# A change to a kernel

A Trainium2 kernel in Tile. Each change is traced through the code before it is run; then its result is given, and at the end why.

## The inputs

From the reference program:

~~~python
D_MODEL = 1024
BATCH = 1
SEQ = 512
DEPTH = 2
MIX_WIDTH = D_MODEL
CONV_CH = MIX_WIDTH // 2
CONV_GROUPS = 8
CONV_K = 31
DIFF_WIDTH = MIX_WIDTH - CONV_CH
HEAD_DIM = 64
N_DIFF_HEADS = DIFF_WIDTH // (2 * HEAD_DIM)
D_FF = 2816
NUM_BUCKETS = 32
MAX_DISTANCE = 128
BLOCK_Q = 128
EPS = 1e-6
IN_COLS = 2 * CONV_CH + 3 * DIFF_WIDTH
kernel_name = "hybrid_conformer_conv_diffattn_macaron"
_drawn_inputs = setup_inputs
def setup_inputs(seed: int = 0) -> dict:
    key = jax.random.key(seed)
    ks = jax.random.split(key, 24)
    f32 = jnp.float32
    def nrm(k, shape, scale):
        return jax.random.normal(k, shape, f32) * scale
    def gain(k, shape):
        return 1.0 + 0.02 * jax.random.normal(k, shape, f32)
    L = DEPTH
    return {
        "x": jax.random.normal(ks[0], (BATCH, SEQ, D_MODEL), f32),
        "rel_bias": nrm(ks[1], (NUM_BUCKETS, N_DIFF_HEADS), 0.5),
        "ffn1_norm": gain(ks[2], (L, D_MODEL)),
        "ffn1_w_gate": nrm(ks[3], (L, D_MODEL, D_FF), D_MODEL ** -0.5),
        "ffn1_w_up": nrm(ks[4], (L, D_MODEL, D_FF), D_MODEL ** -0.5),
        "ffn1_w_down": nrm(ks[5], (L, D_FF, D_MODEL), D_FF ** -0.5),
        "mix_norm": gain(ks[6], (L, D_MODEL)),
        "w_in": nrm(ks[7], (L, D_MODEL, IN_COLS), D_MODEL ** -0.5),
        "conv_w": nrm(ks[8], (L, CONV_K, CONV_CH), CONV_K ** -0.5),
        "conv_b": nrm(ks[9], (L, CONV_CH), 0.02),
        "conv_norm": gain(ks[10], (L, CONV_CH)),
        "q_norm": gain(ks[11], (L, HEAD_DIM)),
        "k_norm": gain(ks[12], (L, HEAD_DIM)),
        "lambda_q1": nrm(ks[13], (L, HEAD_DIM), 0.1),
        "lambda_k1": nrm(ks[14], (L, HEAD_DIM), 0.1),
        "lambda_q2": nrm(ks[15], (L, HEAD_DIM), 0.1),
        "lambda_k2": nrm(ks[16], (L, HEAD_DIM), 0.1),
        "subln_norm": gain(ks[17], (L, 2 * HEAD_DIM)),
        "w_out": nrm(ks[18], (L, MIX_WIDTH, D_MODEL), MIX_WIDTH ** -0.5),
        "ffn2_norm": gain(ks[19], (L, D_MODEL)),
        "ffn2_w_gate": nrm(ks[20], (L, D_MODEL, D_FF), D_MODEL ** -0.5),
        "ffn2_w_up": nrm(ks[21], (L, D_MODEL, D_FF), D_MODEL ** -0.5),
        "ffn2_w_down": nrm(ks[22], (L, D_FF, D_MODEL), D_FF ** -0.5),
    }
def setup_inputs(seed=0):
    import zlib
    import numpy as np
    out = dict(_drawn_inputs(seed))
    spreads = {}
    factors = {'ffn1_norm': 4.381,
     'conv_norm': 16.654,
     'q_norm': 5.292,
     'k_norm': 6.567,
     'lambda_q1': 2.735,
     'subln_norm': 15.885,
     'ffn2_norm': 6.408}
    for name, (base, spread) in spreads.items():
        noise = np.random.default_rng([zlib.crc32(name.encode()), seed]).standard_normal(out[name].shape)
        drawn = base * np.exp(spread * noise) if base else spread * noise
        out[name] = __import__('jax').numpy.asarray(drawn.astype(out[name].dtype))
    for name, factor in factors.items():
        out[name] = (out[name] * factor).astype(out[name].dtype)
    return out
~~~

## The kernel

This version passes the check below. Parts that the changes do not touch are left out, as marked.

~~~python
import math
from contextlib import ExitStack
import numpy as np
import concourse.bass as bass
import concourse.tile as tile
from concourse import mybir
from concourse._compat import with_exitstack
from concourse.masks import make_identity
F32 = mybir.dt.float32
F32R = mybir.dt.float32r
I32 = mybir.dt.int32
AF = mybir.ActivationFunctionType
ALU = mybir.AluOpType
AX = mybir.AxisListType
P = 128
DEPTH = 2
SEQ = 512
DM = 1024
KT = DM // P
NT = SEQ // P
DFF = 2816
FT = DFF // P
HALF = FT // 2
CC = 512
CT = CC // P
TAPS = 31
PAD = TAPS - 1
HEADS = 4
HD = 64
VD = 2 * HD
NBUCKET = 32
MAXDIST = 128
EPS = 1e-6
MASK = -1e30
RLEN = 640
STATS_AT = 5
HS = SEQ // 2
PARTS = ((0, 6), (6, 8), (14, 8))
PLAIN = PARTS[0][1]
SPACE = 392
POOL_TAPS = (TAPS, 0, 0, 10)
_COLS = [
    ("ffn1_norm", KT), ("mix_norm", KT), ("ffn2_norm", KT), ("conv_w", CT * TAPS),
    ("conv_b", CT), ("conv_norm", CT), ("q_norm", 1), ("k_norm", 1), ("subln_norm", 1),
]
_AT, NPAR = {}, 0
for _n, _w in _COLS:
    _AT[_n] = NPAR
    NPAR += _w
def lambda_init(layer):
    return 0.8 - 0.6 * math.exp(-0.3 * layer)
@with_exitstack
def trunk(ctx: ExitStack, tc: tile.TileContext, xt, par, lamv, relb, onehot,
          gu1, dn1, wag, wqkv, wout, gu2, dn2, out):
    nc = tc.nc
    V, S, G, T = nc.vector, nc.scalar, nc.gpsimd, nc.tensor
    const = ctx.enter_context(tc.tile_pool(name="const", bufs=1))
    small = ctx.enter_context(tc.tile_pool(name="small", bufs=2))
    act = ctx.enter_context(tc.tile_pool(name="act", bufs=1))
    wp = ctx.enter_context(tc.tile_pool(name="wp", bufs=1))
    tmp = ctx.enter_context(tc.tile_pool(name="tmp", bufs=2))
    psum = ctx.enter_context(tc.tile_pool(name="psum", bufs=1, space=bass.MemoryType.PSUM))
    dram = ctx.enter_context(tc.tile_pool(name="dram", bufs=1, space=bass.MemoryType.DRAM))
    def f32(ap):
        return ap.bitcast(F32)
    BANKS = {"mm": 2, "sc": 2, "po": 2, "tp": 1, "y": 1}
    def bank(tag, name):
        return psum.tile([P, 512], F32, tag=tag, name=name, bufs=BANKS[tag])
    RING = {"wraw": 5, "whi": 4, "wlo": 4, "wraw2": 2, "whi2": 2, "wlo2": 2}
    def ring(tag, n=1024):
        dt = F32 if "raw" in tag else F32R
        return wp.tile([P, n], dt, tag=tag, name=tag, bufs=RING[tag])
    def parts_of(raw, hi, lo, eng=None):
        S.activation(hi, raw, AF.Copy)
        (eng or V).tensor_tensor(out=lo, in0=raw, in1=f32(hi), op=ALU.subtract)
    def chunk(src, eng=None):
        raw, hi, lo = ring("wraw"), ring("whi"), ring("wlo")
        nc.sync.dma_start(raw, src)
        parts_of(raw, hi, lo, eng)
        return hi, lo
    def gather(src, blocks, eng=None):
        raw, hi, lo = ring("wraw"), ring("whi"), ring("wlo")
        n = 0
        while n < len(blocks):
            (half, b), w = blocks[n], 1
            while (b + w) % 8 and n + w < len(blocks) and blocks[n + w] == (half, b + w):
                w += 1
            c = b % 8
            nc.sync.dma_start(raw[:, n * P : (n + w) * P], src[half, b // 8][:, c * P : (c + w) * P])
            n += w
        c = slice(0, len(blocks) * P)
        parts_of(raw[:, c], hi[:, c], lo[:, c], eng)
        return hi, lo
    def sums(g, u):
        h = slice(0, 512), slice(512, 1024)
        w = {}
        def give(name, t, n, raw):
            w[name] = tuple(p[:, h[n]] for p in t)
            parts_of(raw, *w[name])
        whole = ring("wraw")
        nc.sync.dma_start(whole, g)
        two = ring("wraw")
        nc.sync.dma_start(two[:, h[0]], g[:, h[0]])
        nc.sync.dma_start(two[:, h[1]], u[:, h[1]])
        u2 = ring("wraw2", 512)
        nc.sync.dma_start(u2, u[:, h[1]])
        nc.gpsimd.dma_start(
            two.rearrange("p (b c) -> p b c", b=2), u[:, h[0]].unsqueeze(1).broadcast_to([P, 2, 512]), accum_op=ALU.add
        )
        more = ring("wraw")
        G.tensor_tensor(more[:, h[0]], two[:, h[1]], whole[:, h[0]], op=ALU.add)
        G.tensor_tensor(more[:, h[1]], more[:, h[0]], whole[:, h[1]], op=ALU.add)
        t = ring("whi"), ring("wlo")
        parts_of(whole, *t)
        for n, name in enumerate(("g1", "g2")):
            w[name] = tuple(p[:, h[n]] for p in t)
        t = ring("whi"), ring("wlo")
        give("u2u1", t, 0, two[:, h[1]])
        give("g1u2u1", t, 1, more[:, h[0]])
        give("u2", (ring("whi2", 512), ring("wlo2", 512)), 0, u2)
        t = ring("whi"), ring("wlo")
        give("all", t, 0, more[:, h[1]])
        give("g1u1", t, 1, two[:, h[0]])
        return w
    def mm3(ps, w, x, start, stop, pin=False):
        (wh, wl), (xh, xl) = w, x
        first = T.matmul(ps, wh, xh, start=start, stop=False)
        if pin:
            tc.keep_in_program_order(first)
        T.matmul(ps, wh, xl, start=False, stop=False)
        T.matmul(ps, wl, xh, start=False, stop=stop)
    x = act.tile([P, KT, SEQ], F32, tag="x", name="x")
    acth = act.tile([P, KT, SEQ], F32R, tag="acth", name="acth")
    actl = act.tile([P, KT, SEQ], F32R, tag="actl", name="actl")
    pars = []
    for l in range(DEPTH):
        pt = const.tile([P, NPAR], F32, tag=f"par{l}", name=f"par{l}")
        pars.append(pt)
    for l in range(DEPTH):
        nc.scalar.dma_start(pars[l], par[l])
    lead = [[ring("wraw"), ring("whi"), ring("wlo")] for _ in range(4)]
    for half in range(2):
        h, kk = slice(half * 512, (half + 1) * 512), range(half * KT // 2, (half + 1) * KT // 2)
        nc.sync.dma_start(x[:, kk[0], :], xt[kk[0]])
        for n, (raw, hi, lo) in enumerate(lead):
            nc.sync.dma_start(raw[:, h], gu1[0, n // 2, n % 2][:, h])
            parts_of(raw[:, h], hi[:, h], lo[:, h])
        for k in kk[1:]:
            nc.sync.dma_start(x[:, k, :], xt[k])
    lead = [[tuple(t[1:]) for t in lead[2 * m : 2 * m + 2]] for m in range(2)]
    ident = const.tile([P, P], F32, tag="ident", name="ident")
    make_identity(nc, ident)
    ones = const.tile([P, P], F32, tag="ones", name="ones")
    G.memset(ones, 1.0)
    ones_r = const.tile([P, P + SPACE], F32R, tag="ones_r", name="ones_r")[:, :P]
    V.tensor_scalar(ones_r, ones, 1.0, None, op0=ALU.mult)
    mhalf = const.tile([P, 16], F32, tag="mhalf", name="mhalf")
    G.memset(mhalf, -0.5)
    def col(l, name, i=0):
        c = _AT[name] + i
        return pars[l][:, c : c + 1]
    def rsqrt(v, n, use=""):
        y = small.tile([P, n], F32, tag=f"rs_y{n}{use}", name="rs_y")
        G.tensor_tensor(y, v, mhalf[:, :n], op=ALU.pow)
        return y
    def rows_rstd(s, dim, use="", pin=False):
        ps = bank("y", "ps_rows")
        for j in range(NT):
            mm = T.transpose(ps[:, j * P : (j + 1) * P], s[:, j * P : (j + 1) * P], ident)
            if pin:
                tc.keep_in_program_order(mm)
        v = small.tile([P, NT], F32, tag=f"rowv{use}", name="rowv")
        V.tensor_reduce(v, ps.rearrange("p (j c) -> p j c", j=NT), axis=AX.X, op=ALU.add)
        V.tensor_scalar(v, v, 1.0 / dim, EPS, op0=ALU.mult, op1=ALU.add)
        return rsqrt(v, NT, use), v
    def spread(rc, tag, pin=False, split=False):
        parts, dt, left = [rc], F32, ones
        if split:
            hi = small.tile([P, NT], F32R, tag="rc_hi", name="rc_hi")
            V.tensor_scalar(hi, rc, 1.0, None, op0=ALU.mult)
            lo = small.tile([P, NT], F32, tag="rc_lo", name="rc_lo")
            V.tensor_tensor(lo, rc, f32(hi), op=ALU.subtract)
            parts, dt, left = [f32(hi), lo], F32R, ones_r
        ps = bank("y", "ps_spread")
        for n, part in enumerate(parts):
            dg = tmp.tile([P, NT, P], dt, tag=("diag", "sq")[n], name="diag", bufs=1 + n)
            V.tensor_tensor(
                dg, ident.unsqueeze(1).broadcast_to([P, NT, P]),
                part.unsqueeze(2).broadcast_to([P, NT, P]), op=ALU.mult,
            )
            mm = T.matmul(ps, left, dg.rearrange("p j c -> p (j c)"), start=n == 0, stop=n == len(parts) - 1)
            if pin:
                tc.keep_in_program_order(mm)
        r = act.tile([P, SEQ], F32, tag=tag, name=tag)
        S.activation(r, ps, AF.Copy)
        return r
    class Prep:
        def __init__(self, l, gain):
            self.l, self.gain = l, gain
            self.hi, self.lo = acth, actl
            self.s = tmp.tile([P, SEQ], F32, tag="ssum", name="ssum", bufs=1)
        def tile(self, k):
            g = col(self.l, self.gain, k)
            S.activation(self.hi[:, k, :], x[:, k, :], AF.Copy, scale=g)
            V.scalar_tensor_tensor(
                self.lo[:, k, :], x[:, k, :], g, f32(self.hi[:, k, :]), op0=ALU.mult, op1=ALU.subtract
            )
            if k == 0:
                S.activation(self.s, x[:, k, :], AF.Square)
            else:
                sq = tmp.tile([P, SEQ], F32, tag="sq", name="sq")
                S.activation(sq, x[:, k, :], AF.Square)
                G.tensor_tensor(self.s, self.s, sq, op=ALU.add)
        def __getitem__(self, k):
            return self.hi[:, k, :], self.lo[:, k, :]
    def wpart(w, b, n=P):
        return w[0][:, b * n : (b + 1) * n], w[1][:, b * n : (b + 1) * n]
    def products(pr, w, ps, i, pin=False):
        for k in range(KT):
            mm3(ps, wpart(w[i], k), pr[k], k == 0, k == KT - 1, pin=pin and k == 0)
    def lead_products(pr, w, ps):
        for k in range(KT):
            for n in range(2):
                for i in range(2):
                    mm3(ps[n][i], wpart(w[n][i], k), pr[k], k == 0, k == KT - 1)
        rc, v = rows_rstd(pr.s, DM)
        return rc, v, spread(rc, "rb", split=True)
    def first_products(pr, w, ps, early=False):
        if not early:
            rc, v = rows_rstd(pr.s, DM)
            r = spread(rc, "rb", split=True)
        for k in range(KT):
            if early and k == STATS_AT:
                rc, v = rows_rstd(pr.s, DM, pin=True)
            for i in range(2):
                mm3(ps[0][i], wpart(w[0][i], k), pr[k], k == 0, k == KT - 1, pin=early and k in (0, STATS_AT))
        for i in range(2):
            for k in range(KT):
                if early and i == 0 and k == STATS_AT:
                    r = spread(rc, "rb", pin=True)
                mm3(ps[1][i], wpart(w[1][i], k), pr[k], k == 0, k == KT - 1, pin=early and k in (0, STATS_AT))
        return rc, v, r
    def pair_banks(turn):
        tag = ("sc", "po", "mm")[turn % 3]
        return [bank(tag, "ps_pair") for _ in range(2)]
    class Halves:
        def __init__(self, fp, pr, r):
            self.th = fp.tile([P, 3, KT // 2, HS], F32R, tag="th", name="th")
            self.tl = fp.tile([P, 3, KT // 2, HS], F32R, tag="tl", name="tl")
            self.whole = []
            free = [(fp, tag, 1) for tag in ("hh6", "hh7", "hl6", "hl7")]
            free += [(wp, tag, 2) for tag in ("whi2", "wlo2") for _ in range(2)]
            a, b = slice(0, HS), slice(HS, SEQ)
            for j in range(KT // 2):
                for k in (j, j + KT // 2):
                    pool, tag, bufs = free.pop()
                    h = pool.tile([P, SEQ], F32, tag=tag, name="hn", bufs=bufs)
                    V.scalar_tensor_tensor(h, x[:, k, :], col(pr.l, pr.gain, k), r, op0=ALU.mult, op1=ALU.mult)
                    self.whole.append((k, h))
                (_, ha), (_, hb) = self.whole[-2:]
                t = fp.tile([P, 3, HS], F32, tag="ht", name="ht", bufs=2)
                V.tensor_tensor(t[:, 1], hb[:, b], ha[:, b], op=ALU.subtract)
                V.tensor_tensor(ha[:, b], ha[:, a], ha[:, b], op=ALU.subtract)
                V.scalar_tensor_tensor(t[:, 0], ha[:, b], -1.0, hb[:, b], op0=ALU.mult, op1=ALU.subtract)
                V.scalar_tensor_tensor(t[:, 2], t[:, 0], -1.0, hb[:, a], op0=ALU.mult, op1=ALU.subtract)
                S.activation(self.th[:, :, j, :], t, AF.Copy)
                V.tensor_tensor(self.tl[:, :, j, :], t, f32(self.th[:, :, j, :]), op=ALU.subtract)
        def settle(self):
            for k, h in self.whole:
                S.activation(acth[:, k, :], h, AF.Copy)
                V.tensor_tensor(actl[:, k, :], h, f32(acth[:, k, :]), op=ALU.subtract)
        def get(self, name):
            if name[0] == "t" and name != "t1":
                n = int(name[1]) - 2
                return lambda j: (self.th[:, n, j, :], self.tl[:, n, j, :])
            k0, c = {"b11": (0, 0), "t1": (0, HS), "b21": (KT // 2, 0), "b22": (KT // 2, HS)}[name]
            return lambda j: (acth[:, k0 + j, c : c + HS], actl[:, k0 + j, c : c + HS])
    def seven(halves, w, banks, fp, before, last):
        a, d = banks[0][:, :HS], banks[0][:, HS:]
        b, c = banks[1][:, :HS], banks[1][:, HS:]
        two = banks[1].rearrange("p (n c) -> p n c", n=2)
        keep = fp.tile([P, 4, HS], F32, tag="gn", name="keep", bufs=2)
        g = keep[:, 0::2]
        def go(ps, wt, xt, first=False):
            at = halves.get(xt)
            for j in range(KT // 2):
                (wh, wl), (xh, xl) = wpart(w[wt], j), at(j)
                for i, (l, r) in enumerate(((wh, xh), (wh, xl), (wl, xh))):
                    mm = T.matmul(ps, l, r, start=first and i == j == 0, stop=False, skip_group_check=True)
                    if i == j == 0:
                        tc.keep_in_program_order(mm)
        go(c, "u2u1", "t1", first=True)
        S.activation(keep[:, 3], c, AF.Copy)
        go(d, "u2", "t4", first=True)
        before()
        go(a, "g1", "b11")
        S.activation(keep[:, :2], banks[0].rearrange("p (n c) -> p n c", n=2), AF.Copy)
        go(b, "g2", "b21")
        if not last:
            go(c, "all", "b22")
        go(a, "g1u2u1", "t2")
        S.activation(keep[:, 2], a, AF.Copy)
        if last:
            go(c, "all", "b22")
        V.tensor_tensor(two, two, g, op=ALU.add)
        S.activation(g, two, AF.Silu)
        def rest():
            go(a, "g1u1", "t3")
            V.tensor_tensor(d, a, keep[:, 3], op=ALU.add)
            V.tensor_tensor(a, a, keep[:, 1], op=ALU.add)
            us = banks[0].rearrange("p (n c) -> p n c", n=2)
            V.scalar_tensor_tensor(us, us, -1.0, g, op0=ALU.mult, op1=ALU.mult)
            return banks[0]
        return rest
    def ffn(pr, gu, dn, after, lead=None, aside=None):
        with tc.tile_pool(name="ffn", bufs=1) as fp:
            r = halves = None
            for m0, many in PARTS:
                hh, held, late = [], [], []
                def gated(n, us):
                    hi = fp.tile([P, SEQ], F32R, tag=f"hh{n}", name="hh")
                    lo = fp.tile([P, SEQ], F32R, tag=f"hl{n}", name="hl")
                    S.activation(hi, us, AF.Copy)
                    V.tensor_tensor(lo, us, f32(hi), op=ALU.subtract)
                    hh.append((hi, lo))
                def finish():
                    if late:
                        n, rest = late.pop()
                        gated(n, rest())
                for mm in range(many):
                    m = m0 + mm
                    if m == 4 and aside:
                        aside()
                    if m >= PLAIN:
                        w = sums(gu[m, 0], gu[m, 1])
                        late.append((mm, seven(halves, w, pair_banks(m), fp, finish, mm == many - 1)))
                        continue
                    w = lead[m] if lead and m < 2 else [chunk(gu[m, 0]), chunk(gu[m, 1])]
                    held.append((mm, w, pair_banks(m)))
                    if m == 0:
                        continue
                    if m == 1:
                        first = lead_products if lead else first_products
                        _, _, r = first(pr, [h[1] for h in held], [h[2] for h in held])
                    else:
                        for i in range(2):
                            products(pr, w, held[-1][2][i], i)
                    for n, _, ps in held:
                        gs = fp.tile([P, 2, SEQ], F32, tag="gn", name="gs", bufs=2)
                        us = gs[:, 1]
                        V.tensor_tensor(gs[:, 0], ps[0], r, op=ALU.mult)
                        S.activation(gs[:, 0], gs[:, 0], AF.Silu)
                        V.tensor_tensor(us, ps[1], r, op=ALU.mult)
                        V.tensor_tensor(us, us, gs[:, 0], op=ALU.mult)
                        gated(n, us)
                    held = []
                    if m == 1:
                        halves = Halves(fp, pr, r)
                finish()
                if m0 == 0:
                    halves.settle()
                blocks = [divmod(m0 + kk, HALF) for kk in range(many)]
                blocks = [(half, m * HALF + f) for m in range(KT) for half, f in blocks]
                w = None
                for m in range(KT):
                    ps = bank(("sc", "po", "mm")[(m0 + many + m) % 3], "ps_d")
                    for kk in range(many):
                        b = m * many + kk
                        if b % 8 == 0:
                            w = gather(dn, blocks[b : b + 8])
                        mm3(ps, wpart(w, b % 8), hh[kk], kk == 0, kk == many - 1)
                    V.scalar_tensor_tensor(x[:, m, :], ps, 0.5, x[:, m, :], op0=ALU.mult, op1=ALU.add)
                    if m0 + many == FT:
                        after(m)
    bias = const.tile([P, HEADS, SEQ], F32, tag="bias", name="bias")
    def make_bias():
        ext = small.tile([NBUCKET + 1, HEADS], F32, tag="relb", name="relb", bufs=1)
        V.memset(ext, MASK)
        nc.gpsimd.dma_start(ext[:NBUCKET, :], relb)
        d1 = dram.tile([HEADS, RLEN], F32, tag="d1", name="d1")
        for a, n in ((0, 512), (512, RLEN - 512)):
            oh = tmp.tile([P, SEQ], F32, tag="sq", name="oneh")[: NBUCKET + 1, :n]
            nc.gpsimd.dma_start(oh, onehot[:, a : a + n])
            row = tmp.tile([P, SEQ], F32, tag="sq", name="brow")[:HEADS, :n]
            ps = bank("tp", "ps_bias")
            T.matmul(ps[:HEADS, :n], ext, oh, start=True, stop=True)
            V.tensor_scalar(row, ps[:HEADS, :n], -1.0, None, op0=ALU.mult)
            nc.gpsimd.dma_start(d1[:, a : a + n], row)
        d2 = dram.tile([HEADS, P, RLEN], F32, tag="d2", name="d2")
        nc.gpsimd.dma_start(d2, d1.unsqueeze(1).broadcast_to([HEADS, P, RLEN]))
        skew = bass.AP(d2.tensor, d2.offset + P - 1, [[RLEN - 1, P], [P * RLEN, HEADS], [1, SEQ]])
        nc.gpsimd.dma_start(bias, skew)
    nlam, gq, gsub, ghalf = [], [], [], []
    def make_scalars():
        for l in range(DEPTH):
            lv = tmp.tile([P, SEQ], F32, tag="sq", name="lamv")[:, : 4 * HD].rearrange("p (n d) -> p n d", n=4)
            nc.gpsimd.dma_start(lv, lamv[l].partition_broadcast(P))
            pr = tmp.tile([P, SEQ], F32, tag="sq", name="lamp")[:, : 2 * HD].rearrange("p (n d) -> p n d", n=2)
            V.tensor_tensor(pr[:, 0, :], lv[:, 0, :], lv[:, 1, :], op=ALU.mult)
            V.tensor_tensor(pr[:, 1, :], lv[:, 2, :], lv[:, 3, :], op=ALU.mult)
            d = small.tile([P, 2], F32, tag="lamd", name="lamd", bufs=1)
            V.tensor_reduce(d, pr, axis=AX.X, op=ALU.add)
            e = small.tile([P, 2], F32, tag="lame", name="lame", bufs=1)
            S.activation(e, d, AF.Exp)
            nl = const.tile([P, 1], F32, tag=f"nlam{l}", name=f"nlam{l}")
            V.scalar_tensor_tensor(nl, e[:, 1:2], -lambda_init(l), e[:, 0:1], op0=ALU.add, op1=ALU.subtract)
            nlam.append(nl)
            g = const.tile([P, 2], F32, tag=f"gq{l}", name=f"gq{l}")
            V.memset(g, 0.0)
            for m in range(2):
                d = slice(m * HD, (m + 1) * HD)
                V.scalar_tensor_tensor(
                    g[d, m : m + 1], col(l, "q_norm")[d], -math.sqrt(HD), col(l, "k_norm")[d],
                    op0=ALU.mult, op1=ALU.mult,
                )
            gq.append(g)
            g = const.tile([P, 1], F32, tag=f"gsub{l}", name=f"gsub{l}")
            V.tensor_scalar(g, col(l, "subln_norm"), math.sqrt(VD) * (1.0 - lambda_init(l)), None, op0=ALU.mult)
            gsub.append(g)
            g = const.tile([P, CT], F32, tag=f"ghalf{l}", name=f"ghalf{l}")
            c = _AT["conv_norm"]
            V.tensor_scalar(g, pars[l][:, c : c + CT], 0.5, None, op0=ALU.mult)
            ghalf.append(g)
            c = _AT["conv_w"]
            V.tensor_scalar(pars[l][:, c : c + CT * TAPS], pars[l][:, c : c + CT * TAPS], 0.5, None, op0=ALU.mult)
    def mixer(l, pr, after):
        with tc.tile_pool(name="mix", bufs=1) as mp, tc.tile_pool(name="mt", bufs=2) as mt:
            us = [None] * CT
            row = {}
            turn = iter(range(12))
            held = []
            def conv_in(c):
                w = [chunk(wag[l, c, i], V if c < 3 else G) for i in range(2)]
                held.append((c, w, pair_banks(next(turn))))
                if c == 0:
                    return
                if c == 1:
                    row["c"], v, row["b"] = first_products(
                        pr, [h[1] for h in held], [h[2] for h in held], early=True
                    )
                    row["eps"] = small.tile([P, NT], F32, tag="rowe", name="rowe")
                    V.tensor_scalar(row["eps"], v, HD * EPS, None, op0=ALU.mult)
                    S.activation(small.tile([P, NT], F32, tag="rowx", name="rowx"), row["eps"], AF.Exp)
                else:
                    for i in range(2):
                        products(pr, w, held[-1][2][i], i)
                for n, _, ps in held:
                    gl = mt.tile([P, SEQ], F32, tag="gl", name="gl", bufs=1)
                    V.tensor_tensor(gl, ps[1], row["b"], op=ALU.mult)
                    S.activation(gl, gl, AF.Tanh, scale=0.5)
                    al = ps[0]
                    V.scalar_tensor_tensor(al, gl, 1.0, al, op0=ALU.add, op1=ALU.mult)
                    u = mp.tile([P, PAD + SEQ], F32, tag="u", name="u", bufs=4)
                    G.memset(u[:, :PAD], 0.0)
                    V.tensor_tensor(u[:, PAD:], al, row["b"], op=ALU.mult)
                    us[n] = u
                held.clear()
            qz = mp.tile([P, 2, HEADS, SEQ], F32, tag="qz", name="qz")
            kt = mp.tile([P, HEADS, SEQ], F32, tag="kt", name="kt")
            vv = mp.tile([P, NT, HEADS, VD], F32, tag="vv", name="vv")
            wts, qns = {}, {}
            def project(which, pair):
                if pair == 0:
                    wts[which] = [chunk(wqkv[l, which, kc], G) for kc in range(KT // 2)]
                w = wts[which]
                js = (2 * pair, 2 * pair + 1)
                ps = pair_banks(next(turn))
                for k in range(KT):
                    wh, wl = wpart(w[k // 2], k % 2, 512)
                    xh, xl = pr[k]
                    for n, j in enumerate(js):
                        t = slice(j * P, (j + 1) * P)
                        T.matmul(ps[n], xh[:, t], wh, start=k == 0, stop=False)
                        T.matmul(ps[n], xh[:, t], wl, start=False, stop=False)
                        T.matmul(ps[n], xl[:, t], wh, start=False, stop=k == KT - 1)
                ep = row["eps"][:, js[0] : js[1] + 1].unsqueeze(2).broadcast_to([P, 2, 8])
                ss = bank("tp", "ps_ss")[:, :16].rearrange("p (j g) -> p j g", j=2)
                for n, j in enumerate(js):
                    sq = tmp.tile([P, SEQ], F32, tag="sq", name="sq")
                    S.activation(sq, ps[n], AF.Square)
                    V.tensor_reduce(ss[:, n, :], sq.rearrange("p (g d) -> p g d", d=HD), axis=AX.X, op=ALU.add)
                v = small.tile([P, 2, 8], F32, tag="qkv", name="qkv", bufs=2)
                V.tensor_tensor(v, ss, ep, op=ALU.add)
                rq = rsqrt(v.rearrange("p j g -> p (j g)"), 16).rearrange("p (j g) -> p j g", j=2)
                for n, j in enumerate(js):
                    qn = mt.tile([P, SEQ], F32, tag="e0", name="qn", bufs=4)
                    V.tensor_tensor(
                        qn.rearrange("p (g d) -> p g d", d=HD), ps[n].rearrange("p (g d) -> p g d", d=HD),
                        rq[:, n, :].unsqueeze(2).broadcast_to([P, 8, HD]), op=ALU.mult,
                    )
                    qns[which, j] = qn, ps[n]
            def project_values(j):
                if 2 not in wts:
                    wts[2] = [chunk(wqkv[l, 2, kc], G) for kc in range(KT // 2)]
                t = slice(j * P, (j + 1) * P)
                ps = bank("mm", "ps_v")
                for k in range(KT):
                    wh, wl = wpart(wts[2][k // 2], k % 2, 512)
                    xh, xl = pr[k]
                    T.matmul(ps, xh[:, t], wh, start=k == 0, stop=False)
                    T.matmul(ps, xh[:, t], wl, start=False, stop=False)
                    T.matmul(ps, xl[:, t], wh, start=False, stop=k == KT - 1)
                S.activation(vv[:, j].rearrange("p h d -> p (h d)"), ps, AF.Copy, scale=row["c"][:, j : j + 1])
            def to_features(which, pair):
                for j in (2 * pair, 2 * pair + 1):
                    qn, pt = qns[which, j]
                    for h in range(HEADS):
                        T.transpose(pt[:, h * P : (h + 1) * P], qn[:, h * P : (h + 1) * P], ident)
                    pt = pt.rearrange("p (h t) -> p h t", h=HEADS)
                    t = slice(j * P, (j + 1) * P)
                    if which == 1:
                        S.activation(kt[:, :, t], pt, AF.Copy)
                    else:
                        for m in range(2):
                            S.activation(qz[:, m, :, t], pt, AF.Copy, scale=gq[l][:, m : m + 1])
            ch, cl = acth, actl
            ys = [None] * CT
            csum = mp.tile([P, SEQ], F32, tag="csum", name="csum")
            def conv_square(c, y):
                if c == 0:
                    S.activation(csum, y, AF.Square)
                else:
                    sq = mt.tile([P, SEQ], F32, tag="csq", name="csq", bufs=1)
                    S.activation(sq, y, AF.Square)
                    G.tensor_tensor(csum, csum, sq, op=ALU.add)
            def conv_taps(c, n):
                wc = _AT["conv_w"] + c * TAPS
                yp = None
                if n:
                    yp = mp.tile([P, SEQ], F32, tag="yp%d" % (n < TAPS), name="yp")
                    G.tensor_scalar(yp, us[c][:, 0:SEQ], pars[l][:, wc : wc + 1], col(l, "conv_b", c),
                                    op0=ALU.mult, op1=ALU.add)
                    for t in range(1, n):
                        p = mt.tile([P, SEQ], F32, tag="prod", name="prod")
# ... lines 535 to 554 left out
            def conv_finish():
                rcv = spread(rows_rstd(csum, CC, "c")[0], "rb")
                for c in range(CT):
                    z = ys[c]
                    hg = ghalf[l][:, c : c + 1]
                    G.tensor_tensor(z, z, rcv, op=ALU.mult)
                    th = mt.tile([P, SEQ], F32, tag="gl", name="th", bufs=1)
                    S.activation(th, z, AF.Tanh, scale=hg)
                    V.scalar_tensor_tensor(z, th, 1.0, z, op0=ALU.add, op1=ALU.mult)
                    S.activation(ch[:, c, :], z, AF.Copy, scale=hg)
                    V.scalar_tensor_tensor(cl[:, c, :], z, hg, f32(ch[:, c, :]), op0=ALU.mult, op1=ALU.subtract)
            steps = [(i, h) for i in reversed(range(NT)) for h in range(HEADS)]
            sums, pos, maps, ats = {}, {}, {}, {}
            def softmaxes(i, h):
                W = (i + 1) * P
                tq = slice(i * P, W)
                if h == 0:
                    sums[i] = small.tile([P, 2, HEADS], F32, tag="sums", name="sums")
                scs = [bank(tag, "ps_sc")[:, :W] for tag in ("sc", "po")]
                e0 = mt.tile([P, SEQ], F32, tag="e0", name="e", bufs=4)[:, :W]
# ... lines 575 to 577 left out
                for m, (sc, e) in enumerate(zip(scs, (e0, scs[1]))):
                    mn = small.tile([P, 1], F32, tag=f"mn{m}", name="mn")
# ... lines 580 to 584 left out
                r2 = small.tile([P, 1], F32, tag="r2", name="r2")
                V.reciprocal(r2, sm[:, 1, h : h + 1])
                c2 = small.tile([P, 1], F32, tag="c2", name="c2")
# ... lines 588 to 590 left out
            def keys_first(i, h):
                pt = bank("tp", "ps_at")
                for j in range(i + 1):
                    t = slice(j * P, (j + 1) * P)
                    T.transpose(pt[:, t], maps[i, h][:, t], ident)
                at = mt.tile([P, SEQ], F32, tag="at", name="at")
                S.activation(at[:, : (i + 1) * P], pt[:, : (i + 1) * P], AF.Copy)
                ats[i, h] = at
            def values(i, h):
# ... lines 600 to 607 left out
                se = small.tile([P, HEADS], F32, tag="se", name="se")
                V.scalar_tensor_tensor(se, sums[i][:, 0, :], VD * EPS, sums[i][:, 0, :], op0=ALU.mult, op1=ALU.mult)
                sq = tmp.tile([P, SEQ], F32, tag="sq", name="sq")
                S.activation(sq, po, AF.Square)
                so = small.tile([P, HEADS], F32, tag="so", name="so")
# ... lines 613 to 615 left out
                ov = mt.tile([P, HEADS, VD], F32, tag="ov", name="ov")
# ... lines 617 to 622 left out
            def block_out(i):
                tq = slice(i * P, (i + 1) * P)
                po = pos[i]
                for h in range(HEADS):
                    T.transpose(po[:, h * P : (h + 1) * P], outs[i][:, h, :], ident)
                pt = po.rearrange("p (h t) -> p h t", h=HEADS)
                S.activation(ch[:, CT:, tq], pt, AF.Copy, scale=gsub[l])
                V.scalar_tensor_tensor(
                    cl[:, CT:, tq], pt, gsub[l], f32(ch[:, CT:, tq]), op0=ALU.mult, op1=ALU.subtract
                )
            def attend(n):
                if n < len(steps):
                    softmaxes(*steps[n])
                if 2 <= n < len(steps) + 2:
                    keys_first(*steps[n - 2])
                if 3 <= n < len(steps) + 3:
                    values(*steps[n - 3])
                if n >= 5 and steps[n - 5][1] == HEADS - 1:
                    block_out(steps[n - 5][0])
# ... lines 642 to 677 left out
    for k in range(KT):
        pr.tile(k)
    def aside():
        make_scalars()
        make_bias()
    for l in range(DEPTH):
        nxt = {}
        def then(l2, gain):
            def after(m):
                if m == 0:
                    nxt["p"] = Prep(l2, gain)
                nxt["p"].tile(m)
            return after
        def last(m):
            nc.sync.dma_start(out[m], x[:, m, :])
# ... lines 693 to 710 left out
def _layout(inp):
    a = {k: np.asarray(v) for k, v in inp.items()}
    L = DEPTH
# ... lines 714 to 743 left out
_ORDER = ["xt", "par", "lamv", "relb", "onehot", "gu1", "dn1", "wag", "wqkv", "wout", "gu2", "dn2"]
def kernel(**inputs):
# ... lines 746 to 749 left out
    args = [
        nc.dram_tensor(f"in_{n}", arrays[n].shape, mybir.dt.from_np(arrays[n].dtype), kind="ExternalInput").ap()
        for n in _ORDER
    ]
    args.append(nc.dram_tensor("out_0", (KT, P, SEQ), F32, kind="ExternalOutput").ap())
# ... lines 755 to 760 left out
~~~

## The check

Each version is built for the chip and then run in the instruction-level simulator with its race detector on. The run must end, and the outputs must be finite and agree with the reference within bounds. A version can fail by a data race, a semaphore race, a deadlock, NaN or inf, wrong values, a read of memory that it has not written, or a refusal by the build. The simulator fills memory that was never written with NaN and refuses most reads of bytes that still belong to an earlier tile. Tile gives a tile its slot at its first write; tiles of one tag take their slots in the order in which the code first writes them, while other ready work may be reordered; a deadlock over slots is found when the kernel is built.

## Change 1, to the kernel above

~~~diff
--- before.py
+++ after.py
@@ -35,9 +35,12 @@
 RLEN = 640
 STATS_AT = 5
 HS = SEQ // 2
-PARTS = ((0, 6), (6, 8), (14, 8))
-PLAIN = PARTS[0][1]
-SPACE = 392
+PARTS = (
+    ((0, 1, 2, 3, 4, 5), "first"),
+    ((6, 11, 7, 12, 8, 13), "seven"),
+    ((14, 17, 15, 18, 16, 19), "seven"),
+    ((9, 10, 20, 21), "plain"),
+)
 POOL_TAPS = (TAPS, 0, 0, 10)
 _COLS = [
     ("ffn1_norm", KT), ("mix_norm", KT), ("ffn2_norm", KT), ("conv_w", CT * TAPS),
@@ -150,10 +153,9 @@
     lead = [[tuple(t[1:]) for t in lead[2 * m : 2 * m + 2]] for m in range(2)]
     ident = const.tile([P, P], F32, tag="ident", name="ident")
     make_identity(nc, ident)
-    ones = const.tile([P, P], F32, tag="ones", name="ones")
-    G.memset(ones, 1.0)
-    ones_r = const.tile([P, P + SPACE], F32R, tag="ones_r", name="ones_r")[:, :P]
-    V.tensor_scalar(ones_r, ones, 1.0, None, op0=ALU.mult)
+    ones_r = const.tile([P, P], F32R, tag="ones_r", name="ones_r")
+    V.tensor_scalar(ones_r, ident, 0.0, 1.0, op0=ALU.mult, op1=ALU.add)
+    ones = f32(ones_r)
     mhalf = const.tile([P, 16], F32, tag="mhalf", name="mhalf")
     G.memset(mhalf, -0.5)
     def col(l, name, i=0):
@@ -248,13 +250,11 @@
             self.th = fp.tile([P, 3, KT // 2, HS], F32R, tag="th", name="th")
             self.tl = fp.tile([P, 3, KT // 2, HS], F32R, tag="tl", name="tl")
             self.whole = []
-            free = [(fp, tag, 1) for tag in ("hh6", "hh7", "hl6", "hl7")]
-            free += [(wp, tag, 2) for tag in ("whi2", "wlo2") for _ in range(2)]
+            free = [fp.tile([P, 4, SEQ], F32, tag=tag, name="hn")[:, n] for tag in ("yh", "yl") for n in range(4)]
             a, b = slice(0, HS), slice(HS, SEQ)
             for j in range(KT // 2):
                 for k in (j, j + KT // 2):
-                    pool, tag, bufs = free.pop()
-                    h = pool.tile([P, SEQ], F32, tag=tag, name="hn", bufs=bufs)
+                    h = free.pop()
                     V.scalar_tensor_tensor(h, x[:, k, :], col(pr.l, pr.gain, k), r, op0=ALU.mult, op1=ALU.mult)
                     self.whole.append((k, h))
                 (_, ha), (_, hb) = self.whole[-2:]
@@ -304,18 +304,128 @@
             go(c, "all", "b22")
         V.tensor_tensor(two, two, g, op=ALU.add)
         S.activation(g, two, AF.Silu)
-        def rest():
+        def rest(out=None):
             go(a, "g1u1", "t3")
             V.tensor_tensor(d, a, keep[:, 3], op=ALU.add)
             V.tensor_tensor(a, a, keep[:, 1], op=ALU.add)
             us = banks[0].rearrange("p (n c) -> p n c", n=2)
-            V.scalar_tensor_tensor(us, us, -1.0, g, op0=ALU.mult, op1=ALU.mult)
-            return banks[0]
+            to = us if out is None else out.rearrange("p (n c) -> p n c", n=2)
+            V.scalar_tensor_tensor(to, us, -1.0, g, op0=ALU.mult, op1=ALU.mult)
+            return banks[0] if out is None else out
         return rest
+    class Hidden:
+        def __init__(self, fp, n):
+            self.fp, self.n, self.parts = fp, n, [None] * (2 * n)
+            self.th = fp.tile([P, 3, n, HS], F32R, tag="yh", name="yh")
+            self.tl = fp.tile([P, 3, n, HS], F32R, tag="yl", name="yl")
+        def add(self, mm, rest):
+            j, second = divmod(mm, 2)
+            a, b = slice(0, HS), slice(HS, SEQ)
+            h = tmp.tile([P, SEQ], F32, tag="sq", name="hid")
+            rest(h)
+            if not second:
+                V.tensor_tensor(h[:, b], h[:, a], h[:, b], op=ALU.subtract)
+                self.held = h
+            k = second * self.n + j
+            hi = self.fp.tile([P, SEQ], F32R, tag=f"hh{mm}", name="hh")
+            lo = self.fp.tile([P, SEQ], F32R, tag=f"hl{mm}", name="hl")
+            S.activation(hi, h, AF.Copy)
+            V.tensor_tensor(lo, h, f32(hi), op=ALU.subtract)
+            self.parts[k] = hi, lo
+            if second:
+                ha, hb = self.held, h
+                t = self.fp.tile([P, 3, HS], F32, tag="ht", name="ht", bufs=2)
+                V.scalar_tensor_tensor(t[:, 0], ha[:, b], -1.0, hb[:, b], op0=ALU.mult, op1=ALU.subtract)
+                V.scalar_tensor_tensor(t[:, 1], t[:, 0], -1.0, ha[:, a], op0=ALU.mult, op1=ALU.subtract)
+                V.scalar_tensor_tensor(t[:, 2], t[:, 0], -1.0, hb[:, a], op0=ALU.mult, op1=ALU.add)
+                S.activation(self.th[:, :, j, :], t, AF.Copy)
+                V.tensor_tensor(self.tl[:, :, j, :], t, f32(self.th[:, :, j, :]), op=ALU.subtract)
+        def get(self, name):
+            if name[0] == "t" and name != "t1":
+                n = int(name[1]) - 2
+                return lambda j: (self.th[:, n, j, :], self.tl[:, n, j, :])
+            k0, c = {"b11": (0, 0), "t1": (0, HS), "b21": (self.n, 0), "b22": (self.n, HS)}[name]
+            return lambda j: tuple(t[:, c : c + HS] for t in self.parts[k0 + j])
+    def load_blocks(dst, src, m, fs):
+        n = 0
+        while n < len(fs):
+            half, f = divmod(fs[n], HALF)
+            b, w = m * HALF + f, 1
+            while n + w < len(fs) and fs[n + w] == fs[n] + w and f + w < HALF and (b + w) % 8:
+                w += 1
+            c = b % 8
+            nc.sync.dma_start(dst[:, n * P : (n + w) * P], src[half, b // 8][:, c * P : (c + w) * P])
+            n += w
+    def down_sums(dn, m, m2, f1, f2):
+        c = len(f1) * P
+        h = slice(0, c), slice(c, 2 * c)
+        whole, two, u1, more = ring("wraw"), ring("wraw"), ring("wraw2", 512), ring("wraw")
+        load_blocks(two[:, h[0]], dn, m2, f2)
+        load_blocks(u1[:, h[0]], dn, m2, f1)
+        load_blocks(whole[:, h[0]], dn, m, f1)
+        load_blocks(whole[:, h[1]], dn, m, f2)
+        G.tensor_tensor(two[:, h[1]], two[:, h[0]], u1[:, h[0]], op=ALU.add)
+        G.tensor_tensor(more[:, h[0]], two[:, h[1]], whole[:, h[0]], op=ALU.add)
+        G.tensor_tensor(more[:, h[1]], more[:, h[0]], whole[:, h[1]], op=ALU.add)
+        G.tensor_tensor(u1[:, h[0]], u1[:, h[0]], whole[:, h[0]], op=ALU.add)
+        w = {}
+        for raw, names in ((two, ("u2", "u2u1")), (whole, ("g1", "g2")), (more, ("g1u2u1", "all")), (u1, ("g1u1",))):
+            two_ = len(names) > 1
+            hi, lo = (ring("whi"), ring("wlo")) if two_ else (ring("whi2", 512), ring("wlo2", 512))
+            e = slice(0, c * len(names))
+            parts_of(raw[:, e], hi[:, e], lo[:, e])
+            for n, name in enumerate(names):
+                w[name] = hi[:, h[n]], lo[:, h[n]]
+        return w
+    def seven_down(hid, w, banks, fp, m, m2, first):
+        a, d = banks[0][:, :HS], banks[0][:, HS:]
+        b, c = banks[1][:, :HS], banks[1][:, HS:]
+        n = hid.n
+        keep = fp.tile([P, 4, HS], F32, tag="gn", name="keep", bufs=2)
+        begun = set()
+        def go(ps, wt, xt, js=range(n)):
+            at = hid.get(xt)
+            bank_of = 0 if ps is a or ps is d else 1
+            for i, j in enumerate(js):
+                (wh, wl), (xh, xl) = wpart(w[wt], j), at(j)
+                for l, (s, r) in enumerate(((wh, xh), (wh, xl), (wl, xh))):
+                    mm = T.matmul(ps, s, r, start=bank_of not in begun, stop=False, skip_group_check=True)
+                    begun.add(bank_of)
+                    if i == l == 0:
+                        tc.keep_in_program_order(mm)
+        def save(i, ps):
+            S.activation(keep[:, i], ps, AF.Copy, scale=0.5)
+        most, rest = (range(n - 1), range(n - 1, n)) if first else (range(n), ())
+        go(c, "u2u1", "t1")
+        save(3, c)
+        go(a, "g1", "b11")
+        save(0, a)
+        go(b, "g2", "b21", most)
+        go(d, "u2", "t4", most)
+        go(c, "all", "b22", most)
+        go(a, "g1u2u1", "t2", most)
+        if rest:
+            go(b, "g2", "b21", rest)
+            go(c, "all", "b22", rest)
+            go(d, "u2", "t4", rest)
+            go(a, "g1u2u1", "t2", rest)
+        save(1, d)
+        save(2, a)
+        halves_of = lambda t: t.rearrange("p (n c) -> p n c", n=2)
+        xm, xn = x[:, m, :], x[:, m2, :]
+        V.scalar_tensor_tensor(xm, banks[1], 0.5, xm, op0=ALU.mult, op1=ALU.add)
+        V.tensor_tensor(halves_of(xm), halves_of(xm), keep[:, 0::2], op=ALU.add)
+        V.tensor_tensor(halves_of(xn), halves_of(xn), keep[:, 1::2], op=ALU.subtract)
+        go(a, "g1u1", "t3")
+        V.scalar_tensor_tensor(halves_of(xn), a.unsqueeze(1).broadcast_to([P, 2, HS]), -0.5, halves_of(xn),
+                               op0=ALU.mult, op1=ALU.add)
     def ffn(pr, gu, dn, after, lead=None, aside=None):
         with tc.tile_pool(name="ffn", bufs=1) as fp:
             r = halves = None
-            for m0, many in PARTS:
+            turn = iter(range(100))
+            for fs, kind in PARTS:
+                many = len(fs)
+                hid = Hidden(fp, many // 2) if kind == "seven" else None
                 hh, held, late = [], [], []
                 def gated(n, us):
                     hi = fp.tile([P, SEQ], F32R, tag=f"hh{n}", name="hh")
@@ -326,17 +436,19 @@
                 def finish():
                     if late:
                         n, rest = late.pop()
-                        gated(n, rest())
-                for mm in range(many):
-                    m = m0 + mm
+                        if hid:
+                            hid.add(n, rest)
+                        else:
+                            gated(n, rest())
+                for mm, m in enumerate(fs):
+                    if kind != "first":
+                        w = sums(gu[m, 0], gu[m, 1])
+                        late.append((mm, seven(halves, w, pair_banks(next(turn)), fp, finish, mm == many - 1)))
+                        continue
                     if m == 4 and aside:
                         aside()
-                    if m >= PLAIN:
-                        w = sums(gu[m, 0], gu[m, 1])
-                        late.append((mm, seven(halves, w, pair_banks(m), fp, finish, mm == many - 1)))
-                        continue
                     w = lead[m] if lead and m < 2 else [chunk(gu[m, 0]), chunk(gu[m, 1])]
-                    held.append((mm, w, pair_banks(m)))
+                    held.append((mm, w, pair_banks(next(turn))))
                     if m == 0:
                         continue
                     if m == 1:
@@ -357,22 +469,30 @@
                     if m == 1:
                         halves = Halves(fp, pr, r)
                 finish()
-                if m0 == 0:
+                if kind == "first":
                     halves.settle()
-                blocks = [divmod(m0 + kk, HALF) for kk in range(many)]
+                if hid:
+                    f1, f2 = sorted(fs[0::2]), sorted(fs[1::2])
+                    for m in range(KT // 2):
+                        w = down_sums(dn, m, m + KT // 2, f1, f2)
+                        seven_down(hid, w, pair_banks(next(turn)), fp, m, m + KT // 2, m == 0)
+                    continue
+                blocks = [divmod(f, HALF) for f in fs]
                 blocks = [(half, m * HALF + f) for m in range(KT) for half, f in blocks]
-                w = None
+                w = banks = None
                 for m in range(KT):
-                    ps = bank(("sc", "po", "mm")[(m0 + many + m) % 3], "ps_d")
+                    if m % 2 == 0:
+                        banks = pair_banks(next(turn))
+                    ps = banks[m % 2]
                     for kk in range(many):
                         b = m * many + kk
                         if b % 8 == 0:
                             w = gather(dn, blocks[b : b + 8])
                         mm3(ps, wpart(w, b % 8), hh[kk], kk == 0, kk == many - 1)
                     V.scalar_tensor_tensor(x[:, m, :], ps, 0.5, x[:, m, :], op0=ALU.mult, op1=ALU.add)
-                    if m0 + many == FT:
+                    if kind == "plain":
                         after(m)
-    bias = const.tile([P, HEADS, SEQ], F32, tag="bias", name="bias")
+    table = []
     def make_bias():
         ext = small.tile([NBUCKET + 1, HEADS], F32, tag="relb", name="relb", bufs=1)
         V.memset(ext, MASK)
@@ -389,7 +509,7 @@
         d2 = dram.tile([HEADS, P, RLEN], F32, tag="d2", name="d2")
         nc.gpsimd.dma_start(d2, d1.unsqueeze(1).broadcast_to([HEADS, P, RLEN]))
         skew = bass.AP(d2.tensor, d2.offset + P - 1, [[RLEN - 1, P], [P * RLEN, HEADS], [1, SEQ]])
-        nc.gpsimd.dma_start(bias, skew)
+        table.append(skew)
     nlam, gq, gsub, ghalf = [], [], [], []
     def make_scalars():
         for l in range(DEPTH):
@@ -425,6 +545,8 @@
             V.tensor_scalar(pars[l][:, c : c + CT * TAPS], pars[l][:, c : c + CT * TAPS], 0.5, None, op0=ALU.mult)
     def mixer(l, pr, after):
         with tc.tile_pool(name="mix", bufs=1) as mp, tc.tile_pool(name="mt", bufs=2) as mt:
+            bias = mp.tile([P, HEADS, SEQ], F32, tag="bias", name="bias")
+            nc.gpsimd.dma_start(bias, table[0])
             us = [None] * CT
             row = {}
             turn = iter(range(12))
~~~

### Trace

1. The diff, hunk by hunk.
 - `PARTS` becomes four groups with kinds; `PLAIN` and `SPACE` go.
 - `ones_r` is [P,P], made from `ident`; `ones` is its F32 view.
 - `Halves` takes its eight [P,512] pieces from tags `yh`/`yl` instead of `hh6..hl7` and `whi2/wlo2`.
 - `rest` gets an `out`.
 - `Hidden`, `load_blocks`, `down_sums` and `seven_down` are new: tags `yh`, `yl`, `hh*`, `hl*`, `ht`, `sq`, `gn`, the weight rings, and a pair of PSUM banks.
 - `ffn` walks the groups with a `turn` counter.
 - `bias` moves from `const` to the `mix` pool and is loaded in each mixer from `table[0]`.

2. Does `PARTS` cover 0..21? The groups are 0-5; 6,11,7,12,8,13; 14,17,15,18,16,19; 9,10,20,21. That is 6+6+6+4 = 22, each once. `m == 4` still falls in the "first" group, so `aside()` runs in layer 0 and fills `table` before `mixer` reads `table[0]`.

3. `ones_r`: `ident` times 0 plus 1 gives 1.0 everywhere. `make_identity(nc, ident)` is the earlier writer of all of `ident`. `f32(...)` on a tile is a form already used in `parts_of`. Nothing unwritten is read.

4. Space in the ffn scope. Added: `yh` and `yl` at max(4*512*4, 3*3*256*4) = max(8192, 9216) = 9216 B each, 18432 B. Removed: four 2048 B tags (8192), `bias` (8192), `ones` (512) and 392*4 = 1568. The net is 18432 - 18464 = -32 B. The mixer scope gains 8192 and loses 8192 plus 2080, so neither scope grows.

5. Does `Hidden`'s `yh` (one slot) collide with the `Halves` pieces? The pieces are last read in `halves.settle()`, called at the end of group "first"; the first write of `self.th` is in `add`, in the next group. The second `Hidden` writes only after the first group's `seven_down` reads. Program order makes the release possible, so no slot cycle follows.

6. The `sq` slots (2): an even `add` holds one tile in `self.held`, the odd `add` takes the other and reads both. No other `sq` write is printed between them, since within `ffn` `Prep.tile` runs only in the "plain" down pass. Tags `hh0..hh5` are rewritten by `add` after the previous group's down products read them.

7. PSUM pairs: `pair_banks(next(turn))` rotates sc, po, mm, two banks each. `rest` of trip mm is issued within trip mm+1, so two pairs are live and the third tag is free for the next. In the plain down loop, one pair serves m and m+1.

8. Weight rings in `down_sums`: 3 of 5 `wraw`, 3 of 4 `whi` and `wlo`, 1 of 2 `wraw2`, `whi2`, `wlo2`. The next trip waits for the prior products, which are issued earlier. Column views are 3*128 = 384 wide, so `wpart(w[wt], j)` with j = 0..2 stays inside. The gpsimd adds touch SBUF only.

9. `load_blocks`: group two has f1 = 6,7,8 (half 0) and f2 = 11,12,13 (half 1, f 0..2). At m = 0, b = 6, w reaches 2 and stops at `(b + w) % 8`; block 8 is a second DMA. The last pair, m2 = 7, f = 6: b = 83, c = 3, 83..85 in one run. Plain: 8*4 = 32 blocks, gathered by eights, correct.

10. Start flags in `seven_down`: the first matmul on bank 1 (into `c`) and on bank 0 (into `a`) carry start. The Trainium skill's PSUM page says `first_mm` clears the whole bank's bits and a later write without it overwrites where the bit is clear; so `b` and `d` begin by overwriting and then accumulate. The saves into `keep` of `c` (P5), `a` (P1), `d` and `a` (P1+P6) come before the next writes of those halves in program order.

11. Operand legality: `xm` takes one PSUM input, `banks[1]`; the last instruction one, `a`. `rest` with `out` reads `us` in PSUM and `g` in SBUF. The skill allows at most one PSUM tensor input for a VectorE instruction; each has one.

12. Now the algebra. Put A = [[g1,g2],[-u1,-u2]], B11,B12 = halves of the first hidden tile, B21,B22 of the second. The seven-product form needs T1 = B12-B11, T2 = B22-T1, T3 = B22-B12, T4 = T2-B21.
 In `Halves`: ha.b = B11-B12 = -T1; t0 = -ha.b - hb.b = -T2; t2 = `t[:, 0], -1.0, hb[:, a], op0=ALU.mult, op1=ALU.subtract` = T2-B21 = T4. Then u2·T4 is -P4, as C21 = U3-P4 wants.

13. Same in `Hidden.add`: `V.tensor_tensor(h[:, b], h[:, a], h[:, b], op=ALU.subtract)` gives -T1. t0 = -T2. t1 = T2-B11 = B22-B12 = T3, correct. But t2 is `t[:, 0], -1.0, hb[:, a], op0=ALU.mult, op1=ALU.add`, which is T2+B21. Is a sign folded in elsewhere?

14. Candidates for the compensating sign. `hb` is `rest(h)` with no negation. The slice `b21` goes unnegated into `go(b, "g2", "b21", most)`, where it must be positive for C11. `u2` is `load_blocks(two[:, h[0]], dn, m2, f2)`, also used plus-signed in `u2u1`. The exit is `xn - keep[:, 1::2]` and then `-0.5*a`, that is -(d+a)/2 on the first sequence half.
 Here a = P1+P6+P7 = -u1·B11 - u2·T2. With d = u2·(T2+B21): -(d+a) = u1·B11 - u2·B21. The wanted value is u1·B11 + u2·B21. No line cancels it. `_layout` is partly left out, but a negated f2 block of the second rows would break the second half: -(a+P5) = u1·B12 + u2·B22, which uses the same `u2` plus-signed.

15. Size of the error: 0.5·2·u2·B21 in output rows 512..1023, sequence 0..255, over three f blocks, in both seven groups of each FFN. That is a term as large as the ordinary contributions of those blocks, hence finite but far past rounding.

16. `bias` in the mixer: `nc.gpsimd.dma_start(bias, table[0])` writes all of it before the attention code; the lines of `softmaxes` that read it are left out. `d2` was written whole earlier.

17. Weighing: slots, banks, space and start flags close on the lines above. The sign in `Hidden`'s third combination is wrong on every schedule and raises no error while running. The forecast is finite output that differs from the reference.

Verdict before the run: it gives wrong values (chance of passing: 3 in 100).

### Result

The version deadlocked.

~~~text
DeadlockException: Deadlock detected!
Tile wraw2_1450 (needed by I-1451, InstDMACopy from kernel.py::109) is waiting for a slot of tag 'wraw2' (without tag= or offset=, a tile's tag is its name) of pool 'wp' (bufs=2); all of that tag's slots are held by wraw2_1181, wraw2_1318.
Tile whi2_1197 (needed by I-1199, InstActivation from kernel.py::77) is waiting for a slot of tag 'whi2' (without tag= or offset=, a tile's tag is its name) of pool 'wp' (bufs=2); all of that tag's slots are held by whi2_1065, whi2_954.
Tile hn_326 (needed by I-329, InstTensorScalarPtr from kernel.py::258) is waiting for a slot of tag 'yl' of pool 'ffn' (bufs=1); all of that tag's slots are held by hn_327.
Tile hn_322 (needed by I-347, InstTensorScalarPtr from kernel.py::258) is waiting for a slot of tag 'yh' of pool 'ffn' (bufs=1); all of that tag's slots are held by hn_323.
Tile whi_1055 (needed by I-1057, InstActivation from kernel.py::77) is waiting for a slot of tag 'whi' (without tag= or offset=, a tile's tag is its name) of pool 'wp' (bufs=4); all of that tag's slots are held by whi_898, whi_944, whi_948, whi_958.
Tile ps_pair_884 (needed by I-912, InstMatmult from kernel.py::130) is waiting for a slot of tag 'sc' of pool 'psum' (bufs=2); all of that tag's slots are held by ps_pair_725, ps_pair_883.
Tile wraw_1184 (needed by I-1185, InstTensorTensor from kernel.py::114) is waiting for a slot of tag 'wraw' (without tag= or offset=, a tile's tag is its name) of pool 'wp' (bufs=5); all of that tag's slots are held by wraw_1044, wraw_1046, wraw_1052, wraw_1176, wraw_1178.
If the tiles on a line above must be live at the same time, raise bufs= for their tag or give some of them another tag.
  line 877, in kernel: with tile.TileContext(nc, schedule_with_timeline_sim=True) as tc:
~~~

## Trying a fix

`hn_326` waits for `yl` behind `hn_327`, and `hn_322` for `yh` behind `hn_323`. The `free` comprehension calls `fp.tile` for every `n`: eight tiles of two tags with `bufs` 1, each used through one slice. Step 5 took them for pieces of one tile per tag. `free.pop()` gives `hn_327` to k=0 and `hn_326` to k=4. The first cannot be released before `hb - ha` and `settle`, and the former needs `hn_326`. The blocked reads of `x` also hold back the down updates, hence `ps_pair_725` in `sc`; the ring lines likely follow. A repair needs one tile per tag, sliced four ways; eight slots would cost the space that the change saves. Separately, the wrong sign of step 13, hidden by the deadlock, needs `ALU.subtract`.

~~~diff
--- before.py
+++ after.py
@@ -251,5 +251,6 @@
             self.tl = fp.tile([P, 3, KT // 2, HS], F32R, tag="tl", name="tl")
             self.whole = []
-            free = [fp.tile([P, 4, SEQ], F32, tag=tag, name="hn")[:, n] for tag in ("yh", "yl") for n in range(4)]
+            free = [fp.tile([P, 4, SEQ], F32, tag=tag, name="hn") for tag in ("yh", "yl")]
+            free = [t[:, n] for t in free for n in range(4)]
             a, b = slice(0, HS), slice(HS, SEQ)
             for j in range(KT // 2):
@@ -338,5 +339,5 @@
                 V.scalar_tensor_tensor(t[:, 0], ha[:, b], -1.0, hb[:, b], op0=ALU.mult, op1=ALU.subtract)
                 V.scalar_tensor_tensor(t[:, 1], t[:, 0], -1.0, ha[:, a], op0=ALU.mult, op1=ALU.subtract)
-                V.scalar_tensor_tensor(t[:, 2], t[:, 0], -1.0, hb[:, a], op0=ALU.mult, op1=ALU.add)
+                V.scalar_tensor_tensor(t[:, 2], t[:, 0], -1.0, hb[:, a], op0=ALU.mult, op1=ALU.subtract)
                 S.activation(self.th[:, :, j, :], t, AF.Copy)
                 V.tensor_tensor(self.tl[:, :, j, :], t, f32(self.th[:, :, j, :]), op=ALU.subtract)
~~~

Two tiles now hold all eight pieces, are last read in `settle`, and are gone before `Hidden` first writes `yh` and `yl`. Their 8192 bytes stay below the tag's 9216, so the space total is unchanged. With T2-B21 in the third combination, `xn` receives u1·B11 + u2·B21. The remaining risks are a later slot cycle in `down_sums` that the first one hid, and rounding of the seven-product down step against the bounds; neither shows on the printed lines. Chance of passing: 84 in 100.

The patched version passed the check.

The run confirms that the build now orders all instructions and that the values agree; the patched version was not run on a chip. The patch cures the fault and keeps the change whole, with no place of the same kind left in the printed lines. Slot repair and sign repair ran together, so no run tested either alone; that the sign would have given wrong values rests on step 13's algebra. The two risks named in the forecast did not show.

## Why change 1 failed

The deciding rule is Tile's, as the message gives it: a tag has `bufs` slots, and tiles that must be live together need one each, however small the slice used of each. Before the change the eight pieces had eight slots: `hh6`, `hh7`, `hl6` and `hl7` with one each, `whi2` and `wlo2` with two each.

The second fault has its own rule: the product with `u2` needs T4 = T2-B21, and since `t[:, 0]` holds -T2, the third combination must subtract `hb[:, a]` after the multiplication by -1.0, as `Halves` already does.

On a chip. The build stops while the instructions are being ordered, so no program exists and nothing reaches a chip.

The trace in hindsight. Step 5 went wrong. It tested only whether the pieces collide with `Hidden`, and closed with "no slot cycle follows". Where `fp.tile(...)` stands in the comprehension was never checked; evaluating that line by hand settles it. Step 4's size of 9216 B per tag is right, since a tag takes the size of its largest tile times `bufs`; that figure does not show how many tiles must be live together.

Steps 12 to 15 hold by the algebra, and the patched version has `op1=ALU.subtract` in `Hidden.add`. No run showed that fault by itself, because the build stopped first. Step 17 ranked it first, and its statement that the slots close is false: it carried over step 5's error, and the forecast of a run that ends with finite output fell with it.

To carry over. When one tile per tag replaces several tiles, check whether the `tile()` call stands inside the loop that makes the slices. Count the calls per tag that are live together against `bufs`, before looking at later users of the tag.
